# Two-layer transformer trunk with pooling, GQA and MLA branches and gated FFN

A Trainium2 kernel in Tile, and a series of changes to it. Each change is traced through the code, then its result is given.

Each of two layers normalises its input, projects it, runs a pooling, a GQA and an MLA branch, merges them through gates, and ends with an output projection and a gated FFN. Fp32 operands are split into float32r high and low halves, and `mm3` adds three TensorE passes per product in PSUM. Weights stream by DMA into `rawp` or "s" slots and are split into pairs from `hlp` or "s" slots, some units ahead of their use in `wnext`. ScalarE, VectorE and GpSimd do splits, softmax and norms in [P, 512] tiles, most of them from the 47 slots of tag "s". A host-side `Clock` decides the order in which instructions are traced, and the framework derives the semaphores from the reads and writes in that order.

## The inputs

The reference program's inputs, by name, type and shape:

~~~text
x: float32 [1, 512, 1024]
attn_norm_g: float32 [2, 1024]
w_in: float32 [2, 1024, 4768]
mla_q_norm_g: float32 [2, 256]
mla_w_uq: float32 [2, 256, 768]
mla_kv_norm_g: float32 [2, 128]
mla_w_ukv: float32 [2, 128, 1024]
mla_q_head_g: float32 [2, 96]
mla_k_head_g: float32 [2, 96]
gqa_q_head_g: float32 [2, 64]
gqa_k_head_g: float32 [2, 64]
pool_w: float32 [2, 4, 128, 128]
pool_scale: float32 [2, 512]
w_branch_mla: float32 [2, 512, 1024]
w_branch_gqa: float32 [2, 512, 1024]
w_branch_pool: float32 [2, 512, 1024]
w_out: float32 [2, 1024, 1024]
ffn_norm_g: float32 [2, 1024]
ffn_w_up: float32 [2, 1024, 5632]
ffn_conv_w: float32 [2, 3, 5632]
ffn_conv_b: float32 [2, 5632]
ffn_w_down: float32 [2, 2816, 1024]
~~~

## The kernel

This version passes the check below. Parts that the changes do not touch are left out, as marked.

~~~python
import heapq
from contextlib import ExitStack
import numpy as np
import concourse.bass as bass
import concourse.tile as tile
from concourse import mybir
from concourse._compat import with_exitstack
F32 = mybir.dt.float32
F32R = mybir.dt.float32r
I32 = mybir.dt.int32
AF = mybir.ActivationFunctionType
ALU = mybir.AluOpType
AX = mybir.AxisListType
PSUM = bass.MemoryType.PSUM
P = 128
T = 512
D = 1024
KC = D // P
L = 2
EPS = 1e-6
GRID_W = 64
D_FF = 2816
FC = D_FF // P
WINDOWS = (2, 4, 8, 16)
SLOT = 512
NSLOT = 47
WIDE = 528
NWIDE = 5
RAW = 3
ALONE = 8
EXTRA = (("q", 2, (2, 5)), ("n", 2, (6,)), ("v", 1, (2,)))
SOONER = {1: 4 * KC, 0: 7 * KC}
SPARE = KC
LAG = {2: 1, 1: 4, 0: 8}
PRO = 0.47
MID = 5
PRE_A = 16
PRE_B = 8
LA, LAP, LAF = 3, 4, 6
SIZES = (2, 5, 5, 5, 5)
PLACE = ((0, 1), (2, 3, 4, 5), (0, 1), (2, 3, 4, 5), (0, 1))
KEEP = 3
FORMS = ("11", "12", "1", "22", "2", "4", "3")
SPOTS = ("1", "2")
SKIP = (0, 2, 2, 2, 2)
FETCH = (30, 26, 22, 18)
NEXT = 8
EARLY = {0: (0,), 1: (1, 2), 2: (3,), 3: (4,), 4: (5,), 5: (6,)}
END = object()
RSQRT_BITS = 1597463007.0
SLACK = 35
PLAN = {"gqa": (-4.2, -1.0, -0.2, -0.6, 0.65, 2.411, 4.57, 32.003),
        "mla": (-6.2, -2.9, -1.0, -0.6, 0.64, 1.678, 1.82, 35.5)}
D_ROW, D_OUT, D_IN, D_LAT = 3.4, 3.2, 4.0, 9.0
D_SUM, D_FIRST = 2.0, (2.4, 2.4, 2.0, 2.4)
D_ISSUE, D_ADD = 0.9, 4.5
REST = 0.4
W_BIAS = 2.54
C_BIAS = 0.2
PRM_AG, PRM_FG, PRM_PS, PRM_CQ, PRM_CKV = 0, 8, 16, 20, 22
# ... lines 61 to 63 left out
PRM_B = PRM_W2 + 2 * FC
PRM_MQ = PRM_B + 2 * FC
NPRM = PRM_MQ + 2
C_ID, C_CG, C_SG, C_CM, C_SM, C_EDGE, C_GRP, C_SEL = 0, 128, 384, 640, 768, 896, 960, 1088
NCST = C_SEL + 16
def _order(br):
    r, lag = [], LAG[br]
    for m in range(KC + lag):
        r += [(k, pos.index(m)) for k, b, pos in EXTRA if b == br and m in pos]
        if m < KC:
            r.append(("g", m))
        if m >= lag:
            r.append(("b", m - lag))
    return r
WIDTHS = {"g": [T, T], "b": [T], "q": [384, 384], "n": [T], "v": [T]}
UNITS = {"g": KC, "b": 4, "q": 4, "n": 4, "v": 4}
def _widths():
    r = [384] * KC + [T] * 8 + [T] * KC + [288] * MID + [T] + [288] * (KC - MID)
    r = [("u" if KC + 3 <= n < KC + 6 else "p", wd) for n, wd in enumerate(r)]
    for br in (2, 1, 0):
        late = []
        for k, m in _order(br):
            added = k in "gb" and br == 0 or br == 1 and (k == "v" or k == "g" and 1 <= m <= 3)
            ws = [("u" if added else "p", wd) for wd in WIDTHS[k]]
            if k in "nv":
                late = ws
            else:
                r += ws[:1] + late + ws[1:]
                late = []
    return r + [("v", T)] * 6 + [("u", T)] * (2 * KC - 6)
def _groups():
    e = np.cumsum(SIZES)
    return [(int(b - n), int(b)) for n, b in zip(SIZES, e)]
def _dealt():
    starts = [len(SPOTS) * (c0 - SIZES[0]) + n for (c0, _), n in zip(_groups(), SKIP)]
    at = [0] * (len(SPOTS) * (FC - SIZES[0]))
    for g in range(1, len(SIZES)):
        a, n = starts[g], starts[g + 1 if g + 1 < len(SIZES) else g] - starts[g]
        units = KC * SIZES[g - 1]
        if not n:
            n = len(at) - a
            units -= KEEP * SIZES[g - 1]
        for s in range(n):
            at[a + s] = units * (s + 1) // n - units * s // n
    return at
def _ffn():
    toks, late, dealt = [], [], iter(_dealt())
    for g, (c0, c1) in enumerate(_groups()):
        for n, c in enumerate(range(c0, c1)):
            if g == 0:
                toks += [("u", c, 0), ("u", c, 1)]
                continue
            for f in FORMS:
                toks.append(("f", c, f))
                if f in SPOTS:
                    k = next(dealt)
                    toks += late[:k]
                    late = late[k:]
        late += [("d", g, m, i) for m in range(KC) for i in range(c1 - c0)]
    return toks + late
def _layer_units():
    r = _widths()
    for n in FETCH:
        r.insert(len(r) - n, ("next",))
    for tok in _ffn():
        if tok[0] == "u":
            r += [("u", T), ("p", T), ("next",)]
        elif tok[0] == "f":
            r.append(tok)
        elif (tok[2] * SIZES[tok[1]] + tok[3]) % 4 == 0:
            r.append(("u" if tok[1] < len(SIZES) - 1 and (tok[1] > 0 or tok[2] * SIZES[0] >= 0+4 * 2) else "p", T))
    return r
def _stream():
# ... lines 137 to 167 left out
    def __init__(self, gen, total):
        self.gen, self.total, self.done = gen, total, 0
# ... lines 170 to 175 left out
    def upto(self, target):
        while self.done < min(self.total, round(target)):
            self.step()
# ... lines 179 to 182 left out
class Clock:
    SEM = 0.15
    def __init__(self):
        self.now, self.n, self.heap, self.busy = 0.0, 0, [], False
        self.fin, self.free, self.ready = 0.0, {}, {}
        self.source = self.last = None
    def at(self, dt, fn):
        heapq.heappush(self.heap, (self.now + dt, self.n, fn))
        self.n += 1
# ... lines 192 to 196 left out
    def pop(self):
        t, _, fn = heapq.heappop(self.heap)
        keep, self.now = self.now, t
        busy, self.busy = self.busy, True
        self.fin = t
        fn()
        self.busy = busy
        self.now = keep
    def to(self, t):
        if self.busy:
            return
        while self.heap and self.heap[0][0] <= max(t, self.now):
            self.pop()
        self.now = max(t, self.now)
    def done(self, *key):
        self.ready[key] = self.fin + self.SEM
    def need(self, *keys):
        for k in keys:
            while k not in self.ready:
                self.pop()
            self.to(self.ready[k])
    def has(self, *keys):
        return all(self.ready.get(k, 1e9) <= self.now for k in keys)
    def chain(self, *steps, after=0.2):
        def go(n, source=None):
            if n == len(steps):
                return
            keys, fn = steps[n] if isinstance(steps[n], tuple) else ((), steps[n])
            late = [self.ready.get(k, self.now + 0.5) for k in keys]
            if late and max(late) > self.now:
                self.at(max(late) - self.now, lambda: go(n))
                return
            self.fin, self.source, self.last = self.now, source, None
            fn()
            source, self.source = self.last, None
            self.at(max(0.0, self.fin - self.now), lambda: go(n + 1, source))
        self.at(after, lambda: go(0))
    def drain(self):
        while self.heap:
            self.pop()
class Engine:
    TABLE = {AF.Exp: 2, AF.Tanh: 2, AF.Silu: 3}
    def __init__(self, ck, eng, kind):
        self.ck, self.eng, self.kind, self.table = ck, eng, kind, 0
# ... lines 241 to 245 left out
    def activation(self, out, in_, func, **k):
        t = self.TABLE.get(func)
        if t and t != self.table and not (t == 2 and func is AF.Tanh and self.table == 3):
            self.table = t
            self.ck.took(self.kind, 1.28)
        self._count(out, 0.00084, 0.09 + 0.09 * (len(k) > 0))
        return self.eng.activation(out, in_, func, **k)
    def _two(self, out, *a):
        self._count(out, *((0.14, 0.1) if ALU.pow in a else (0.002145, 0.127) if self.kind == "Pool" else (0.00105, 0.07)))
    def tensor_tensor(self, out, *a):
        self._two(out, *a)
        return self.eng.tensor_tensor(out, *a)
    def scalar_tensor_tensor(self, out, *a):
        self._two(out)
        return self.eng.scalar_tensor_tensor(out, *a)
    def tensor_reduce(self, out, in_, *a, **k):
        self._two(in_)
        return self.eng.tensor_reduce(out, in_, *a, **k)
    def tensor_scalar(self, out, *a):
        self._count(out, *((0.0043, 0.2) if self.kind == "Pool" else (0.00055, 0.07)))
        return self.eng.tensor_scalar(out, *a)
    def tensor_copy(self, out, in_, psum=False):
        self._count(out, 0.00105 if psum else 0.00053, 0.07)
        return self.eng.tensor_copy(out, in_)
    def reciprocal(self, out, in_):
        self._count(out, 0.0084, 0.07)
        return self.eng.reciprocal(out, in_)
    def transpose(self, out, in_):
        self._two(out)
        return self.eng.transpose(out, in_)
    def memset(self, out, v):
        self._count(out, 0.0003, 0.06)
        return self.eng.memset(out, v)
@with_exitstack
def trunk(ctx: ExitStack, tc: tile.TileContext, x, w, prm, gb, cst, out):
# ... lines 281 to 284 left out
    V, A, G = Engine(ck, nc.vector, "DVE"), Engine(ck, nc.scalar, "ACT"), Engine(ck, nc.gpsimd, "Pool")
    PE, SY = nc.tensor, nc.sync
    cp = ctx.enter_context(tc.tile_pool(name="cp", bufs=1))
    rawp = ctx.enter_context(tc.tile_pool(name="rawp", bufs=RAW))
    hlp = ctx.enter_context(tc.tile_pool(name="hlp", bufs=LA + 3))
    mp = ctx.enter_context(tc.tile_pool(name="mp", bufs=4))
    sp = ctx.enter_context(tc.tile_pool(name="sp", bufs=NSLOT))
    wp = ctx.enter_context(tc.tile_pool(name="wp", bufs=NWIDE))
    sm = ctx.enter_context(tc.tile_pool(name="sm", bufs=2))
    pp = ctx.enter_context(tc.tile_pool(name="pp", bufs=1, space=PSUM))
    dp = ctx.enter_context(tc.tile_pool(name="dp", bufs=1, space=bass.MemoryType.DRAM))
    uid = [0]
    def slot(name, dt=F32):
        uid[0] += 1
        t = sp.tile([P, SLOT], dt, tag="s", name=f"{name}_{uid[0]}")
        return t
    def wide(name):
        uid[0] += 1
        return wp.tile([P, WIDE], F32, tag="w", name=f"{name}_{uid[0]}")
    def small(name, shape, dt=F32, bufs=2):
        uid[0] += 1
        t = sm.tile(shape, dt, tag=name, name=f"{name}_{uid[0]}", bufs=bufs)
        return t
    nbank = {"acc": 2, "S": 1, "ST": 2, "AV": 2, "mi": 1}
    banks = {k: [0.0] * n for k, n in nbank.items()}
    def ps(tag):
        while not banks[tag]:
            ck.pop()
        ck.to(heapq.heappop(banks[tag]))
        uid[0] += 1
        t = pp.tile([P, T], F32, tag=tag, name=f"ps_{tag}_{uid[0]}", bufs=nbank[tag])
        return t
# ... lines 317 to 321 left out
    def free(tag):
        heapq.heappush(banks[tag], ck.fin + ck.SEM)
    def f(ap):
        return ap.bitcast(F32)
# ... lines 326 to 332 left out
    def w_dma():
        i = st["dma"]
        t = rawp.tile([P, 1024], F32, tag="raw", name=f"raw{i}") if kinds[i] == 0 else slot("raw")
# ... lines 336 to 339 left out
    def w_until(i):
        while st["dma"] <= min(i, len(swidth) - 1):
            w_dma()
    def w_more():
        while st["dma"] < len(swidth) and held[kinds[st["dma"]]] < room[kinds[st["dma"]]]:
            w_dma()
# ... lines 346 to 353 left out
    def pair(j, own=False):
        if own:
            return slot("fh", F32R), slot("fl", F32R)
        return (hlp.tile([P, T], F32R, tag="wh", name=f"wh{j}"), hlp.tile([P, T], F32R, tag="wl", name=f"wl{j}"))
# ... lines 358 to 391 left out
    def w_early(n):
# ... lines 393 to 395 left out
        w_form(j, units[j][0], units[j][1], True)
    def w_form(j, form, pi, own=False):
        sl = [pieces[pi + n][0] for n in range(4)]
        w_until(sl[3])
# ... lines 400 to 433 left out
    def w_ahead(j):
        while st["split"] <= min(j, len(units) - 1):
            w_split()
    def wnext():
        j = st["use"]
        kinds_ = [units[min(j + i, len(units) - 1)][0] for i in (0, LAP, LAF)]
        n = LAF if kinds_[2] != "p" and any(k not in "puv" for k in kinds_) else LAP if "u" in kinds_[:2] else LA
        w_ahead(j + n if j > LA else j)
        st["use"] += 1
        need(("w", j))
        return halves.pop(j)
    def mm(o, lhsT, rhs, start, stop, again=False):
        PE.matmul(o, lhsT=lhsT, rhs=rhs, start=start, stop=stop, skip_group_check=again)
        n = rhs.shape[-1]
        ck.to(ck.now + (n / 2400.0 + 0.0133 if st["ffn"] else max(0.107, n / 2370.0)))
    def turn(o, src):
        PE.transpose(o, src, ident)
        ck.to(ck.now + 0.107)
    def mm3(o, lh, ll, rh, rl, start, stop, again=False):
        mm(o, lh, rh, start, False, again)
        mm(o, lh, rl, False, False, again)
        mm(o, ll, rh, False, stop, again)
    XM = cp.tile([P, KC, T], F32, tag="XM", name="XM")
    HH = cp.tile([P, KC, T], F32R, tag="HH", name="HH")
    HL = cp.tile([P, KC, T], F32R, tag="HL", name="HL")
    unit = cp.tile([P, P], F32R, tag="unit", name="unit")
    C = cp.tile([P, NCST], F32, tag="C", name="C")
    xsp = dp.tile([KC, P, T], F32, tag="xsp", name="xsp")
    ident = C[:, C_ID:C_ID + P]
    mhalf = cp.tile([P, 1], F32, tag="mhalf", name="mhalf")
    keep = cp.tile([P, 1], F32, tag="keep", name="keep")
    prms = []
    for l in range(L):
        t = cp.tile([P, NPRM], F32, tag=f"prm{l}", name=f"prm{l}")
        prms.append(t)
    def split(hi, lo, src, scale=None, eng=None):
        steps = []
        if scale is None:
# ... lines 472 to 477 left out
    def norm_steps(gen, kc, g, sq):
# ... lines 479 to 481 left out
        def hi():
            A.activation(hh, xk, AF.Copy, scale=g)
            if sq is not None:
                A.activation(t[:, :T], xk, AF.Square)
        def lo():
            V.scalar_tensor_tensor(hl, xk, g, f(hh), ALU.mult, ALU.subtract)
            done("H", gen, kc)
# ... lines 489 to 492 left out
        return [hi, lo, add]
    def rsqrt_steps(a, n, key, eng=None):
        if n == 8:
            return [lambda: G.tensor_tensor(a, a, bc(mhalf, [P, 8]), ALU.pow), lambda: done(*key)]
        y = small("y0", [P, 32])[:, :n]
        t = small("yt", [P, 32])[:, :n]
        def newton(to):
            eng.tensor_tensor(t, y, a, ALU.mult)
            eng.tensor_tensor(t, t, y, ALU.mult)
            eng.tensor_scalar(t, t, -0.5, 1.5, ALU.mult, ALU.add)
            eng.tensor_tensor(to, t, y, ALU.mult)
        def guess():
            V.tensor_scalar(y.bitcast(I32), a.bitcast(I32), -0.5, RSQRT_BITS, ALU.mult, ALU.add)
        return [guess, *[lambda to=to: newton(to) for to in (y, y, a)], lambda: done(*key)]
    def norm_begin(gen, sq):
        t, part = slot("sqT"), small("prt", [P, 16])
        parts[gen] = part
        chain(([("sq", gen, kc) for kc in range(KC)], lambda: V.transpose(t[:, :T], sq[:, :T])),
              lambda: V.tensor_reduce(part, t[:, :T].rearrange("p (j r) -> p j r", r=32), AX.X, ALU.add),
              lambda: done("prt", gen), after=0.0)
    def norm_finish(gen, out, force=False):
        if gen not in parts or not (force or ck.ready.get(("prt", gen), 1e9) + D_FIRST[gen] <= ck.now):
            return
# ... lines 516 to 520 left out
        def mean():
            V.tensor_scalar(a, s2[:, :16], 1.0 / D, EPS, ALU.mult, ALU.add)
            free("S")
# ... lines 524 to 527 left out
        def rows():
            V.transpose(rbc[:, :T].rearrange("p (j r) -> p j r", r=32), bc(a.unsqueeze(2), [P, 16, 32]))
            done("rbc", gen)
        chain(mean, lambda: G.tensor_tensor(a, a, bc(mhalf, [P, 16]), ALU.pow), tokens, rows, after=0.3)
    def copy(out, in_, psum=True, bias=C_BIAS):
        n = 1
        for d in out.shape[1:]:
            n *= d
        act = max(ck.now, ck.free.get("ACT", 0.0)) + 0.09 + 0.00084 * n
        dve = max(ck.now, ck.free.get("DVE", 0.0)) + 0.07 + (0.00105 if psum else 0.00053) * n
        if dve + bias < act:
            V.tensor_copy(out, in_, psum)
        else:
            A.activation(out, in_, AF.Copy)
    parts = {}
    def bc(ap, shape):
        return ap.to_broadcast(shape)
    def rope_steps(dst, src, cs, sn, shape, half, eng2, eng=None):
        hold = []
        def parts():
            t2 = slot("rp2")
            n = 1
# ... lines 550 to 564 left out
    def layer(l, sq, xsrc):
        pr = prms[l]
        G1, G2 = 2 * l, 2 * l + 1
        def col(i):
            return pr[:, i:i + 1]
        MQ, MK = [[mp.tile([P, 4, 4, 96], F32, tag="m", name=f"{n}{l}{g}") for g in range(2)] for n in ("MQ", "MK")]
        gt = slot("gb")
        at(0.5 if l else 8.0, lambda: SY.dma_start(gt[:, :512], gb[l].partition_broadcast(P)))
        tabs = [slot("tabg"), slot("tabg")]
        tabm = slot("tabm")
        gcol = small("gcol", [P, 1], bufs=1)
        def tables():
            V.tensor_tensor(gcol[0:96], pr[0:96, PRM_MQ:PRM_MQ + 1], pr[0:96, PRM_MQ + 1:PRM_MQ + 2], ALU.mult)
            V.tensor_scalar(gcol[0:64], gcol[0:64], 96.0 ** -0.5, None, ALU.mult)
            V.memset(gcol[96:128], 1.0)
            V.tensor_scalar(gt[:, 0:128], gt[:, 0:128], 64.0 ** -0.5, None, ALU.mult)
            V.tensor_scalar(gt[:, 256:384], gt[:, 256:384], 96.0 ** -0.5, None, ALU.mult)
            for tb, o in zip(tabs, (0, 128)):
                for i, c0 in ((0, C_CG), (1, C_SG)):
                    G.tensor_tensor(
                        tb[:, 256 * i:256 * i + 256].rearrange("p (b f) -> p b f", b=4),
                        C[:, c0:c0 + 256].rearrange("p (b f) -> p b f", b=4),
                        bc(gt[:, None, o + 64 * i:o + 64 * i + 64], [P, 4, 64]), ALU.mult)
            for n, (o, c0) in enumerate(((256 + 64, C_CM), (352, C_SM), (384 + 64, C_CM), (480, C_SM))):
                G.tensor_tensor(
                    tabm[:, 128 * n:128 * n + 128].rearrange("p (b f) -> p b f", b=4),
                    C[:, c0:c0 + 128].rearrange("p (b f) -> p b f", b=4),
                    bc(gt[:, None, o:o + 32], [P, 4, 32]), ALU.mult)
        if l:
            at(8.0, tables)
        else:
            chain(([("rt", G1)], tables), after=20.0)
        def tok_major(banks, wd, between=None):
            for kc in range(KC):
                if between and kc == MID:
                    between()
                wh, wl = wnext()
                need(("H", G1, kc))
                if st["use"] <= 2:
                    order = ((HH, wh), (HH, wl), (HL, wh)) if kc == 0 else ((HH, wh), (HL, wh), (HH, wl))
                    for n, (x_, w_) in enumerate(order):
                        for b in range(4):
                            mm(banks[b][:, :wd], x_[:, kc, b * P:b * P + P], w_[:, :wd], kc + n == 0, False)
                    continue
                for b in range(4):
                    bs = slice(b * P, b * P + P)
                    mm3(banks[b][:, :wd], HH[:, kc, bs], HL[:, kc, bs], wh[:, :wd], wl[:, :wd],
                        kc == 0, kc == KC - 1)
        def feat_major(acc, gen):
# ... lines 614 to 621 left out
        def run(gen):
            for _ in gen:
                pass
# ... lines 625 to 629 left out
        def rtok(b):
            return nrm["rt"][:, b:b + 1]
# ... lines 632 to 640 left out
        def lat_mean():
            for c0, n in ((0, 256), (1, 128)):
                V.tensor_scalar(ssc[:, :, c0:c0 + 1], ssc[:, :, c0:c0 + 1], 1.0 / n, EPS, ALU.mult, ALU.add)
# ... lines 644 to 697 left out
        def lat_turn():
            d = dp.tile([4, P, 384], F32, tag=f"dl{l}", name=f"dl{l}")
# ... lines 700 to 721 left out
        VG, KAB = [], []
# ... lines 723 to 726 left out
        for j in range(2):
            KAB.append((slot("ka", F32R), slot("kb", F32R)))
        def set_ones():
            for vh, _ in VG:
                V.memset(f(vh[:, :, 64:65]), 1.0)
            for _, kb in KAB:
                V.memset(f(kb[64:128, :T]), 1.0)
        at(14.0, set_ones)
        tok_major(gqb, T)
        gqo = [slot("gqr") for _ in range(4)]
        def gq_square(b):
            j = slot("gqs")
            A.activation(j[:, :T], gqb[b], AF.Square, scale=rtok(b))
            def sums():
                V.tensor_reduce(ssr[:, 8 * b:8 * b + 8], j[:, :T].rearrange("p (h f) -> p h f", f=64),
                                AX.X, ALU.add)
                done("gqs", l, b)
            chain(sums, after=ck.fin - ck.now + 0.1)
# ... lines 745 to 752 left out
        def gq_mean():
            G.tensor_scalar(ssr[:, 0:32], ssr[:, 0:32], 1.0 / 64, EPS, ALU.mult, ALU.add)
        def gq_token():
            s_ = ssr[:, 0:32].rearrange("p (b h) -> p b h", b=4)
            G.tensor_tensor(s_, s_, bc(nrm["rt"].unsqueeze(2), [P, 4, 8]), ALU.mult)
# ... lines 758 to 788 left out
        def heads(t):
            return t[:, :T].rearrange("p (b h f) -> p b h f", b=4, h=2)
        def gk_square():
            A.activation(kj[:, :T], gkn[:, :T], AF.Square)
        def gk_sum():
            V.tensor_reduce(ssr[:, 32:40], kj[:, :T].rearrange("p (h f) -> p h f", f=64), AX.X, ALU.add)
            V.tensor_scalar(ssr[:, 32:40], ssr[:, 32:40], 1.0 / 64, EPS, ALU.mult, ALU.add)
# ... lines 796 to 804 left out
            def lo():
                V.scalar_tensor_tensor(vh[:, :, 65:P], src[:, :, 1:64], rtok(b), f(vh[:, :, 1:64]), ALU.mult,
                                       ALU.subtract)
                V.scalar_tensor_tensor(v0, src[:, :, 0], rtok(b), f(vh[:, :, 0]), ALU.mult, ALU.subtract)
                free(ktags[b])
                done("vg", l, b)
# ... lines 811 to 813 left out
        def gk_turn():
# ... lines 815 to 817 left out
            def hi():
                for j in range(2):
                    ka, kb = KAB[j]
                    js = slice(64 * j, 64 * j + 64)
                    A.activation(ka[0:64, :T], kT[js], AF.Copy)
                    A.activation(ka[64:128, :T], f(ka[0:64, :T]), AF.Copy)
            def lo():
                for j in range(2):
                    ka, kb = KAB[j]
                    js = slice(64 * j, 64 * j + 64)
                    V.tensor_tensor(kb[0:64, :T], kT[js], f(ka[0:64, :T]), ALU.subtract)
                free("S")
                done("kab", l)
            chain(hi, lambda: at(2.2, lo))
        merged = {}
        def gates(br, okey, odst, mode):
# ... lines 834 to 843 left out
            def branch(m):
# ... lines 845 to 858 left out
                def add():
                    (V if mode == "last" else G).tensor_tensor(XM[:, m, :], XM[:, m, :], t[:, :T], ALU.add)
                def fin():
                    SY.dma_start(XM[:, m, :], xsrc[m])
                    done("mrg", l, m)
# ... lines 864 to 888 left out
        VM = {}
# ... lines 890 to 894 left out
        def rotary():
            G.tensor_tensor(kj_, krt, krt, ALU.mult)
# ... lines 897 to 913 left out
        def q_out(g, b, acc):
            j = slot("mqs")
            def copies():
                copy(MQ[g][:, b].rearrange("p h f -> p (h f)"), acc[:, :384])
                free("acc")
            def sums():
                V.tensor_reduce(ss[:, 0, g, b], j[:, :384].rearrange("p (h f) -> p h f", f=96), AX.X, ALU.add)
                done("ssq", l, g, b)
            chain(copies, lambda: A.activation(j[:, :384], MQ[g][:, b].rearrange("p h f -> p (h f)"), AF.Square), sums)
        def q_norm(g):
# ... lines 924 to 926 left out
            r2 = slot("rp2")[:, :T].rearrange("p (b h f) -> p b h f", b=4, h=4)
            def scale(p):
                bs = slice(2 * p, 2 * p + 2)
                G.tensor_tensor(q[:, bs], q[:, bs], bc(ss[:, 0, g, bs].unsqueeze(3), [P, 2, 4, 96]), ALU.mult)
            def part(o, i):
                G.tensor_tensor(r2[:, :, :, o:o + 16], qr[:, :, :, i:i + 16], bc(sn[:, :, :, o:o + 16], [P, 4, 4, 16]),
                                ALU.mult)
            return [lambda: scale(0), lambda: scale(1), lambda: part(0, 16), lambda: part(16, 0),
                    lambda: G.tensor_tensor(qr, qr, bc(cs, [P, 4, 4, 32]), ALU.mult),
                    lambda: G.tensor_tensor(qr, qr, r2, ALU.add), lambda: done("mq", l, g)]
        def make_n(g):
            wh, wl = wnext()
            need(("latT", l, 2))
            lh, ll = lat[2]
            for b in range(4):
                if b:
                    yield
                acc = ps("acc")
                one_block(acc, lh, ll, wh, wl, b)
                n_out(b, acc)
            lat.append((slot("cph", F32R), slot("cpl", F32R)))
            def by_keys():
                for o, src in zip(lat[3], lat[2]):
                    A.activation(o[:, :T].rearrange("p (i b t) -> p i b t", i=4, b=4),
                                 f(src[:, :T]).rearrange("p (b i t) -> p i b t", i=4, b=4), AF.Copy)
                done("latp", l)
            chain(by_keys, after=2.0)
            def sums():
                for i in range(2):
                    G.tensor_tensor(ss[:, 1, i], ss[:, 1, i], bc(kss.unsqueeze(2), [P, 4, 4]), ALU.add)
                G.tensor_scalar(ss[:, 1], ss[:, 1], 1.0 / 96, EPS, ALU.mult, ALU.add)
            chain(([("krr", l), *[("ssn", l, b) for b in range(4)]], sums),
                  *rsqrt_steps(ss[:, 1].rearrange("p g b c -> p (g b c)"), 32, ("ssm", l), G),
                  *[z for i in range(2) for z in k_norm(i)])
        def one_block(acc, lh, ll, wh, wl, b):
            bs = slice(b * P, b * P + P)
            mm3(acc, lh[:, bs], ll[:, bs], wh[:, :T], wl[:, :T], True, True)
        def n_out(b, acc):
            j = slot("mns")
            parts = [(MK[g][:, b, :, 0:64], slice(256 * g, 256 * g + 256)) for g in range(2)]
            def copies():
                for k, s in parts:
                    copy(k, acc[:, s].rearrange("p (h f) -> p h f", h=4))
                free("acc")
            def squares():
                for k, s in parts:
                    A.activation(j[:, s].rearrange("p (h f) -> p h f", h=4), k, AF.Square)
            def sums():
                V.tensor_reduce(ss[:, 1, :, b], j[:, :T].rearrange("p (g h f) -> p g h f", g=2, h=4), AX.X, ALU.add)
                done("ssn", l, b)
            chain(copies, squares, sums)
        def k_norm(g):
            k = MK[g]
            def nope(p):
                bs = slice(2 * p, 2 * p + 2)
                G.tensor_tensor(k[:, bs, :, 0:64], k[:, bs, :, 0:64], bc(ss[:, 1, g, bs].unsqueeze(3), [P, 2, 4, 64]),
                                ALU.mult)
            def rope():
                G.tensor_tensor(k[:, :, :, 64:96], bc(krr[:, :, None, :], [P, 4, 4, 32]),
                                bc(ss[:, 1, g].unsqueeze(3), [P, 4, 4, 32]), ALU.mult)
            return [([("krr", l)], rope), lambda: nope(0), lambda: nope(1), lambda: done("mk", l, g)]
        def make_v(g):
            wh, wl = wnext()
            need(("latp", l))
            lh, ll = lat[3]
            for b in range(4):
                if b:
                    yield
                acc = ps("acc")
                one_block(acc, lh, ll, wh, wl, b)
                v_out(b, acc)
        def v_out(b, acc):
            vs = []
            for g in range(2):
                v = slot("vm", F32R)
                vh = v[:, :T].rearrange("p (h f) -> p h f", f=P)
                G.memset(f(vh[:, :, 64:65]), 1.0)
                v0 = vm0[:, b, 4 * g:4 * g + 4]
                VM[b, g] = (vh, v0)
                vs.append((vh, v0, acc[:, 256 * g:256 * g + 256].rearrange("p (h f) -> p h f", f=64)))
            def hi():
                for vh, _, src in vs:
                    copy(vh[:, :, 0:64], src)
            def lo():
                for vh, v0, src in vs:
                    V.tensor_tensor(vh[:, :, 65:P], src[:, :, 1:64], f(vh[:, :, 1:64]), ALU.subtract)
                for vh, v0, src in vs:
                    V.tensor_tensor(v0, src[:, :, 0], f(vh[:, :, 0]), ALU.subtract)
                free("acc")
                done("vm", l, b, 0)
                done("vm", l, b, 1)
            chain(hi, lo)
        mla_make.update(q=make_q, n=make_n, v=make_v)
        turned = {}
        def block_turn(what, h, srcs, n):
            tr, to = slot("tr"), slot("tf")
            turned[what, h] = to
            d = dp.tile([P, P * n], F32, tag=f"d{what}{l}{h}", name=f"d{what}{l}{h}")
            o = tr[:, :P * n].rearrange("p (j b t) -> p b j t", j=n, b=4)
# ... lines 1026 to 1028 left out
            def put():
                SY.dma_start(d, tr[:, :P * n])
                ck.fin = ck.now + D_OUT
            def get():
                for j in range(n):
                    SY.dma_start(to[32 * j:32 * j + 32, :T].rearrange("f (i c) -> f i c", i=4),
                                 d.rearrange("(i f) (j c) -> j f i c", i=4, j=n)[j])
                ck.fin = ck.now + D_IN
                if n == 3:
                    G.memset(to[96:128, :T], 1.0 if what == "tk" else 0.0)
                done(what, l, h)
            return turn_blocks, put, get
        def mla_turn(what, h):
            m = (MQ if what == "tq" else MK)[h // 4]
            chain(([("mq" if what == "tq" else "mk", l, h // 4)], lambda: None),
                  *block_turn(what, h, [(0, 4, m[:, :, h % 4, :])], 3), after=0.0)
        def attention(kind, fill, okey, odst):
            gqa = kind == "gqa"
            hs, ot = {}, []
            def key(*k):
                return (kind, l) + k
            def t_q(h):
                if gqa:
                    return t_pair(h) if h % 2 == 0 else None
                s = hs.setdefault(h, {})
                need(("tq", l, h))
                qf = turned.pop(("tq", h))
                qa, qb = s["qa"], s["qb"] = slot("qa", F32R), slot("qb", F32R)
                def lo():
                    G.tensor_tensor(qb[:, :T], qf[:, :T], f(qa[:, :T]), ALU.subtract)
                    done(*key("q", h))
                chain(lambda: A.activation(qf[:, :T], qf[:, :T], AF.Copy, scale=gcol),
                      lambda: A.activation(qa[:, :T], qf[:, :T], AF.Copy), lo, after=0.0)
            def t_pair(h):
                if h:
                    need(("tp", l, h))
                    tp = turned.pop(("tp", h))[:, :T]
                else:
                    tp = ps("mi")
                    for b in range(4):
                        need(("gqn", l, b))
                        turn(tp[:, b * P:b * P + P], gqo[b][:, :P])
                need(("kab", l))
                steps = []
                for i in range(2):
                    s = hs[h + i] = {}
                    s["ka"], s["kb"] = KAB[h // 4]
                    qa, qb = s["qa"], s["qb"] = slot("qa", F32R), slot("qb", F32R)
                    own, other = slice(64 * i, 64 * i + 64), slice(64 - 64 * i, P - 64 * i)
                    def hi(qa=qa, qb=qb, own=own):
                        V.memset(f(qb[64:128, :T]), 0.0)
                        A.activation(qa[own, :T], tp[own], AF.Copy)
                    def lo(i=i, qa=qa, qb=qb, own=own, other=other):
                        (G if h else V).tensor_tensor(qa[other, :T], tp[own], f(qa[own, :T]), ALU.subtract)
                        if i == 1 and h == 0:
                            free("mi")
                        A.activation(qb[0:64, :T], qa[own, :T], AF.Copy)
                        done(*key("q", h + i))
                    steps.append((hi, lo))
                chain(steps[0][0], steps[1][0], steps[0][1], steps[1][1])
# ... lines 1089 to 1096 left out
            def t_k(h):
                if gqa:
                    return
                s = hs.setdefault(h, {})
                need(("tk", l, h))
                kf = turned.pop(("tk", h))
                ka, kb = s["ka"], s["kb"] = slot("kh", F32R), slot("kl", F32R)
                def hi():
                    A.activation(ka[:, :T], kf[:, :T], AF.Copy)
                    done(*key("kh", h))
                def lo():
                    G.tensor_tensor(kb[:, :T], kf[:, :T], f(ka[:, :T]), ALU.subtract)
                    done(*key("kl", h))
                chain(hi, lo, after=0.0)
            def s_max(h, b):
                s = hs[h]
                need(key("q", h))
                if not gqa:
                    need(key("kh", h))
                if b == 0:
                    s["nm"] = small("nm", [P, 4], F32R)
                sc = ps("S")
                mm(sc, s["qa"][:, b * P:b * P + P], s["ka"][:, :T], True, True)
                def red():
                    V.tensor_reduce(s["nm"][:, b:b + 1], sc, AX.X, ALU.max, negate=True)
                    free("S")
                def row():
                    (SY, SY, SY, nc.scalar)[b].dma_start(
                        f((s["qb"][64:65] if gqa else s["qa"][96:97])[:, b * P:b * P + P]), f(s["nm"][:, b:b + 1]))
                    if b == 3:
                        ck.fin = ck.now + D_ROW
                        done(*key("m", h))
                chain(red, row)
            def probs(h, k):
                s = hs[h]
                need(key("m", h), key("q", h))
                if not gqa:
                    need(key("kl", h))
                tag = soonest("ST", "mi")
                sc = ps(tag)
                kb_ = slice(k * P, k * P + P)
                if gqa:
                    mm(sc, s["ka"][:, kb_], s["qa"][:, :T], True, False)
                    mm(sc, s["kb"][:, kb_], s["qb"][:, :T], False, True)
                else:
                    mm(sc, s["kb"][:, kb_], s["qa"][:, :T], True, False)
                    mm(sc, s["ka"][:, kb_], s["qb"][:, :T], False, False)
                    mm(sc, s["ka"][:, kb_], s["qa"][:, :T], False, True)
                ph, pl = slot("ph", F32R), slot("pl", F32R)
                s["p", k] = (ph, pl)
                def ex():
                    A.activation(sc, sc, AF.Exp)
                def hi():
                    copy(ph[:, :T], sc)
                    done(*key("ph", h, k))
                def lo():
                    V.tensor_tensor(pl[:, :T], sc, f(ph[:, :T]), ALU.subtract)
                    done(*key("pl", h, k))
                def rest():
                    if k == 0:
                        s["t"] = slot("vt", F32R)
                        A.activation(s["t"][:, :T], sc, AF.Copy, scale=vals(h, k)[1])
                    else:
                        t = s["t"][:, :T]
                        V.scalar_tensor_tensor(t, sc, vals(h, k)[1], f(t),
                                               ALU.mult, ALU.add)
                    free(tag)
                    if k == 3:
                        done(*key("t", h))
                chain(ex, hi, lo, ([("vg", l, k) if gqa else ("vm", l, k, h // 4)], rest))
# ... lines 1167 to 1189 left out
            def o_out(h):
# ... lines 1191 to 1195 left out
                def in_order(o, src):
# ... lines 1197 to 1199 left out
                    A.activation(o, src, AF.Copy)
                def copies():
                    in_order(sums[js, :T], s["av"][64:128])
                    in_order(raw[js, :T], s["av"][0:64])
                    free("AV")
# ... lines 1205 to 1238 left out
            def stretch(p):
                return p if p > 0 else PRO * p
# ... lines 1241 to 1261 left out
            for pos, fn, args in plan:
                spare = SPARE if gqa and not (args[0] == 7 and fn in (av_hi, av_lo, av_rest)) else 0
                target = f0 + (fill.total - f0) * min(1.0, (stretch(pos) - stretch(first)) / (end - stretch(first)))
                fill.upto(min(target, fill.total - spare))
                while fill.done < min(target + SLACK, fill.total - spare) and waiting(fn, *args) and fill.step():
                    pass
                fn(*args)
            fill.finish()
        ogqa, omla = {}, {}
        def units(br):
            return sum(UNITS[k] for k, _ in _order(br))
        rest = {br: Filler(gates(br, *a), units(br)) for br, a in ((1, ("og", ogqa, "add")), (0, ("om", omla, "last")))}
# ... lines 1274 to 1306 left out
        def build_forms(q):
# ... lines 1308 to 1310 left out
            def whole():
                for k, z in ((2 * q, a), (2 * q + 1, b)):
                    V.tensor_scalar(z, XM[:, k, :], col(PRM_FG + k), None, ALU.mult)
            def sums():
                V.tensor_tensor(t[0][:, lo], a[:, hi], a[:, lo], ALU.subtract)
                V.tensor_tensor(t[1][:, lo], b[:, hi], a[:, hi], ALU.subtract)
                V.tensor_tensor(t[0][:, hi], b[:, hi], t[0][:, lo], ALU.subtract)
                V.tensor_tensor(t[1][:, hi], b[:, lo], t[0][:, hi], ALU.subtract)
# ... lines 1319 to 1353 left out
        for n in range(4):
            t = mp.tile([P, 3, T], F32R, tag="m", name=f"act{l}{n}")
# ... lines 1356 to 1380 left out
            def prod():
                V.tensor_tensor(a[:, :T], a[:, :T], gated.pop(c)[:, :T], ALU.mult)
            return steps + [([("gate", l, c)], prod), *split(ah, al, a[:, :T]), lambda: done("act", l, c)]
        def plain(c, part):
# ... lines 1385 to 1394 left out
            u = slot("u")
            def scale():
                V.tensor_tensor(u[:, :T], acc, fin["rbc"][:, :T], ALU.mult)
                free(tag)
            chain(([("rbc", G2)], scale), *convolve(c, part, u))
        quad = {}
        def product(c, name):
# ... lines 1402 to 1422 left out
            lo, hi = slice(0, 256), slice(256, 512)
            def aside(dst, key, tag=None):
                def go():
                    copy(dst, o, bias=0.4)
# ... lines 1427 to 1430 left out
            def add(dst, other, tag=None):
# ... lines 1432 to 1435 left out
                return go
            def scale(t):
                return [([("rbc", G2)], lambda: V.tensor_tensor(t[:, :T], t[:, :T], fin["rbc"][:, :T], ALU.mult))]
            if name == "11":
# ... lines 1440 to 1454 left out
        state = {}
        def half(n, kc, wh, wl):
            ts = slice(256 * n, 256 * n + 256)
            c0, c1 = groups[-1]
# ... lines 1459 to 1536 left out
    def square(kc, t):
        A.activation(t[:, :T], XM[:, kc, :], AF.Square)
        done("sqt", kc)
# ... lines 1540 to 1553 left out
def _blocks(wm, kcs):
    n = wm.shape[1]
    return wm.reshape(kcs, P, n).transpose(1, 0, 2).reshape(P, kcs * n)
def _cut(a):
    return [a[:, c:c + T] for c in range(0, a.shape[1], T)]
def _pack_weights(i):
    res = []
    for l in range(L):
        cq, ckv, kr, gq, gk, gv, pool, gate = np.split(
            i["w_in"][l], np.cumsum([256, 128, 32, 512, 128, 128, 512]), axis=1)
        def rows(*parts):
            wm = np.concatenate(parts, axis=1)
            return [wm[kc * P:kc * P + P] for kc in range(KC)]
# ... lines 1567 to 1575 left out
        for br in (2, 1, 0):
            for k, m in _order(br):
                c = slice(m * P, m * P + P)
                if k == "g":
                    a, b = _cut(_blocks(gate[:, br * D:(br + 1) * D][:, c], KC))
                    res += [a] + late + [b]
                    late = []
                elif k == "b":
                    res += _cut(_blocks(wb[br][:, c], 4))
                elif k == "q":
                    res += [uq[kc * P:kc * P + P, m * 384:m * 384 + 384] for kc in range(2)]
                else:
                    c = slice(0, 64) if k == "n" else slice(64, P)
                    late = [ukv[:, :, c].reshape(P, T)]
        for m in range(KC):
            res += _cut(_blocks(i["w_out"][l][:, m * P:m * P + P], KC))
        up, dn = i["ffn_w_up"][l], i["ffn_w_down"][l]
# ... lines 1593 to 1615 left out
    def cols(v):
        return v.reshape(L, -1, P).transpose(0, 2, 1)
    def ones_after(v):
        return np.concatenate([v[:, :64], np.ones((L, 64), np.float32)], axis=1)
# ... lines 1620 to 1624 left out
    def swap(v):
        n = v.shape[1] // 2
        return np.concatenate([v[:, n:], v[:, :n]], axis=1)
# ... lines 1628 to 1637 left out
    def tok(a):
        return a.astype(np.float32).reshape(4, P, rot).transpose(1, 0, 2).reshape(P, 4 * rot)
# ... lines 1640 to 1654 left out
def kernel(**inputs):
# ... lines 1656 to 1667 left out
    aps = {n: nc.dram_tensor(n, a.shape, mybir.dt.from_np(a.dtype), kind="ExternalInput").ap()
           for n, a in arrays.items()}
    aps["out"] = nc.dram_tensor("out", (KC, P, T), F32, kind="ExternalOutput").ap()
# ... lines 1671 to 1676 left out
~~~

## The check

Each version is built for the chip and then run in the instruction-level simulator with its race detector on. The run must end, and the outputs must be finite and agree with the reference within bounds. A version can fail by a data race (a PSUM bank conflict among them), a semaphore race, a deadlock, NaN or inf, wrong values, a read of memory that it has not written, or a refusal by the build. The simulator fills memory that was never written with NaN and refuses most reads of bytes that still belong to an earlier tile. Tile gives a tile its slot at its first write; tiles of one tag take their slots in the order in which the code first writes them, while other ready work may be reordered; a deadlock over slots is found when the kernel is built.

## Change 1, to the kernel above

~~~diff
--- before.py
+++ after.py
@@ -28,7 +28,7 @@
 NWIDE = 5
 RAW = 3
 ALONE = 8
-EXTRA = (("q", 2, (2, 5)), ("n", 2, (6,)), ("v", 1, (2,)))
+EXTRA = (("q", 2, (2, 5)), ("n", 2, (6, 7)), ("v", 1, (1, 3)))
 SOONER = {1: 4 * KC, 0: 7 * KC}
 SPARE = KC
 LAG = {2: 1, 1: 4, 0: 8}
@@ -49,8 +49,8 @@
 END = object()
 RSQRT_BITS = 1597463007.0
 SLACK = 35
-PLAN = {"gqa": (-4.2, -1.0, -0.2, -0.6, 0.65, 2.411, 4.57, 32.003),
-        "mla": (-6.2, -2.9, -1.0, -0.6, 0.64, 1.678, 1.82, 35.5)}
+PLAN = {"gqa": (-4.2, -1.0, -0.2, -0.3, 0.65, 2.411, 4.57, 32.003),
+        "mla": (-6.2, -2.9, -1.0, -0.4, 0.64, 1.678, 1.82, 35.5)}
 D_ROW, D_OUT, D_IN, D_LAT = 3.4, 3.2, 4.0, 9.0
 D_SUM, D_FIRST = 2.0, (2.4, 2.4, 2.0, 2.4)
 D_ISSUE, D_ADD = 0.9, 4.5
@@ -75,8 +75,8 @@
         if m >= lag:
             r.append(("b", m - lag))
     return r
-WIDTHS = {"g": [T, T], "b": [T], "q": [384, 384], "n": [T], "v": [T]}
-UNITS = {"g": KC, "b": 4, "q": 4, "n": 4, "v": 4}
+WIDTHS = {"g": [T, T], "b": [T], "q": [384, 384], "n": [256], "v": [256]}
+UNITS = {"g": KC, "b": 4, "q": 4, "n": 2, "v": 2}
 def _widths():
     r = [384] * KC + [T] * 8 + [T] * KC + [288] * MID + [T] + [288] * (KC - MID)
     r = [("u" if KC + 3 <= n < KC + 6 else "p", wd) for n, wd in enumerate(r)]
@@ -938,12 +938,14 @@
             wh, wl = wnext()
             need(("latT", l, 2))
             lh, ll = lat[2]
-            for b in range(4):
-                if b:
+            for p in range(2):
+                if p:
                     yield
                 acc = ps("acc")
-                one_block(acc, lh, ll, wh, wl, b)
-                n_out(b, acc)
+                two_blocks(acc, lh, ll, wh, wl, p)
+                n_out(g, p, acc)
+            if g == 0:
+                return
             lat.append((slot("cph", F32R), slot("cpl", F32R)))
             def by_keys():
                 for o, src in zip(lat[3], lat[2]):
@@ -955,26 +957,24 @@
                 for i in range(2):
                     G.tensor_tensor(ss[:, 1, i], ss[:, 1, i], bc(kss.unsqueeze(2), [P, 4, 4]), ALU.add)
                 G.tensor_scalar(ss[:, 1], ss[:, 1], 1.0 / 96, EPS, ALU.mult, ALU.add)
-            chain(([("krr", l), *[("ssn", l, b) for b in range(4)]], sums),
+            chain(([("krr", l), *[("ssn", l, i, p) for i in range(2) for p in range(2)]], sums),
                   *rsqrt_steps(ss[:, 1].rearrange("p g b c -> p (g b c)"), 32, ("ssm", l), G),
                   *[z for i in range(2) for z in k_norm(i)])
-        def one_block(acc, lh, ll, wh, wl, b):
-            bs = slice(b * P, b * P + P)
-            mm3(acc, lh[:, bs], ll[:, bs], wh[:, :T], wl[:, :T], True, True)
-        def n_out(b, acc):
+        def two_blocks(acc, lh, ll, wh, wl, p):
+            for b in (2 * p, 2 * p + 1):
+                bs, os = slice(b * P, b * P + P), slice((b % 2) * 256, (b % 2) * 256 + 256)
+                mm3(acc[:, os], lh[:, bs], ll[:, bs], wh[:, :256], wl[:, :256], True, True)
+        def n_out(g, p, acc):
             j = slot("mns")
-            parts = [(MK[g][:, b, :, 0:64], slice(256 * g, 256 * g + 256)) for g in range(2)]
+            bs = slice(2 * p, 2 * p + 2)
             def copies():
-                for k, s in parts:
-                    copy(k, acc[:, s].rearrange("p (h f) -> p h f", h=4))
+                copy(MK[g][:, bs, :, 0:64], acc.rearrange("p (b h f) -> p b h f", b=2, h=4))
                 free("acc")
-            def squares():
-                for k, s in parts:
-                    A.activation(j[:, s].rearrange("p (h f) -> p h f", h=4), k, AF.Square)
             def sums():
-                V.tensor_reduce(ss[:, 1, :, b], j[:, :T].rearrange("p (g h f) -> p g h f", g=2, h=4), AX.X, ALU.add)
-                done("ssn", l, b)
-            chain(copies, squares, sums)
+                V.tensor_reduce(ss[:, 1, g, bs], j[:, :T].rearrange("p (b h f) -> p b h f", b=2, h=4), AX.X, ALU.add)
+                done("ssn", l, g, p)
+            chain(copies, lambda: A.activation(j[:, :T].rearrange("p (b h f) -> p b h f", b=2, h=4),
+                                               MK[g][:, bs, :, 0:64], AF.Square), sums)
         def k_norm(g):
             k = MK[g]
             def nope(p):
@@ -989,21 +989,22 @@
             wh, wl = wnext()
             need(("latp", l))
             lh, ll = lat[3]
-            for b in range(4):
-                if b:
+            for p in range(2):
+                if p:
                     yield
                 acc = ps("acc")
-                one_block(acc, lh, ll, wh, wl, b)
-                v_out(b, acc)
-        def v_out(b, acc):
+                two_blocks(acc, lh, ll, wh, wl, p)
+                v_out(g, p, acc)
+        def v_out(g, p, acc):
             vs = []
-            for g in range(2):
+            for i in range(2):
+                b = 2 * p + i
                 v = slot("vm", F32R)
                 vh = v[:, :T].rearrange("p (h f) -> p h f", f=P)
                 G.memset(f(vh[:, :, 64:65]), 1.0)
                 v0 = vm0[:, b, 4 * g:4 * g + 4]
                 VM[b, g] = (vh, v0)
-                vs.append((vh, v0, acc[:, 256 * g:256 * g + 256].rearrange("p (h f) -> p h f", f=64)))
+                vs.append((vh, v0, acc[:, 256 * i:256 * i + 256].rearrange("p (h f) -> p h f", f=64)))
             def hi():
                 for vh, _, src in vs:
                     copy(vh[:, :, 0:64], src)
@@ -1013,8 +1014,8 @@
                 for vh, v0, src in vs:
                     V.tensor_tensor(v0, src[:, :, 0], f(vh[:, :, 0]), ALU.subtract)
                 free("acc")
-                done("vm", l, b, 0)
-                done("vm", l, b, 1)
+                done("vm", l, 2 * p, g)
+                done("vm", l, 2 * p + 1, g)
             chain(hi, lo)
         mla_make.update(q=make_q, n=make_n, v=make_v)
         turned = {}
@@ -1586,7 +1587,7 @@
                     res += [uq[kc * P:kc * P + P, m * 384:m * 384 + 384] for kc in range(2)]
                 else:
                     c = slice(0, 64) if k == "n" else slice(64, P)
-                    late = [ukv[:, :, c].reshape(P, T)]
+                    late = [ukv[:, 4 * m:4 * m + 4, c].reshape(P, 256)]
         for m in range(KC):
             res += _cut(_blocks(i["w_out"][l][:, m * P:m * P + P], KC))
         up, dn = i["ffn_w_up"][l], i["ffn_w_down"][l]
~~~

The change splits the MLA n and v projections by head group, each with 256-wide weights and two token blocks per acc bank, and shifts two PLAN offsets. Two things are to be checked: whether the second block's start=True in two_blocks leaves the first block's finished columns of acc intact, and whether _order, _widths and _pack_weights lay these weights in the order make_n(g) and make_v(g) call wnext.

`acc` is a [P, T] F32 tile, 2 KiB per partition, so one PSUM bank. `two_blocks` issues the three matmuls of block 2p into columns 0 to 255, then those of block 2p + 1 into columns 256 to 511. By the PSUM page of the Trainium skill a starting matmul clears the bank's has_written bits and leaves its data. No matmul of block 2p follows that clear, so its finished sums stay, and the second block overwrites only its own 256 columns.

`_order(2)` emits ("n", 0) right before ("g", 6) and ("n", 1) right before ("g", 7). `_order(1)` emits ("v", 0) before ("g", 1) and ("v", 1) before ("g", 3). `_widths` and `_pack_weights` both keep the single 256-wide unit in `late` and lay it between the two units of that gate.

Index m selects heads `4 * m:4 * m + 4`, and `make_n(g)` and `make_v(g)` each call `wnext` once for group g. Two groups by two pairs give the four "ssn" keys that `sums` awaits and all eight "vm" keys. Only group 1 appends lat[3].

Verdict: it passes the check.

Result: the version passed the check.

## Change 2, on top of change 1

~~~diff
--- before.py
+++ after.py
@@ -1046,6 +1046,7 @@
         def attention(kind, fill, okey, odst):
             gqa = kind == "gqa"
             hs, ot = {}, []
+            kd = P if gqa else 96
             def key(*k):
                 return (kind, l) + k
             def t_q(h):
@@ -1056,10 +1057,10 @@
                 qf = turned.pop(("tq", h))
                 qa, qb = s["qa"], s["qb"] = slot("qa", F32R), slot("qb", F32R)
                 def lo():
-                    G.tensor_tensor(qb[:, :T], qf[:, :T], f(qa[:, :T]), ALU.subtract)
+                    G.tensor_tensor(qb[0:96, :T], qf[0:96, :T], f(qa[0:96, :T]), ALU.subtract)
                     done(*key("q", h))
-                chain(lambda: A.activation(qf[:, :T], qf[:, :T], AF.Copy, scale=gcol),
-                      lambda: A.activation(qa[:, :T], qf[:, :T], AF.Copy), lo, after=0.0)
+                chain(lambda: A.activation(qf[0:96, :T], qf[0:96, :T], AF.Copy, scale=gcol[0:96]),
+                      lambda: A.activation(qa[0:96, :T], qf[0:96, :T], AF.Copy), lo, after=0.0)
             def t_pair(h):
                 if h:
                     need(("tp", l, h))
@@ -1076,8 +1077,7 @@
                     s["ka"], s["kb"] = KAB[h // 4]
                     qa, qb = s["qa"], s["qb"] = slot("qa", F32R), slot("qb", F32R)
                     own, other = slice(64 * i, 64 * i + 64), slice(64 - 64 * i, P - 64 * i)
-                    def hi(qa=qa, qb=qb, own=own):
-                        V.memset(f(qb[64:128, :T]), 0.0)
+                    def hi(qa=qa, own=own):
                         A.activation(qa[own, :T], tp[own], AF.Copy)
                     def lo(i=i, qa=qa, qb=qb, own=own, other=other):
                         (G if h else V).tensor_tensor(qa[other, :T], tp[own], f(qa[own, :T]), ALU.subtract)
@@ -1103,10 +1103,11 @@
                 kf = turned.pop(("tk", h))
                 ka, kb = s["ka"], s["kb"] = slot("kh", F32R), slot("kl", F32R)
                 def hi():
-                    A.activation(ka[:, :T], kf[:, :T], AF.Copy)
+                    G.memset(f(ka[96:97, :T]), 1.0)
+                    A.activation(ka[0:96, :T], kf[0:96, :T], AF.Copy)
                     done(*key("kh", h))
                 def lo():
-                    G.tensor_tensor(kb[:, :T], kf[:, :T], f(ka[:, :T]), ALU.subtract)
+                    G.tensor_tensor(kb[0:96, :T], kf[0:96, :T], f(ka[0:96, :T]), ALU.subtract)
                     done(*key("kl", h))
                 chain(hi, lo, after=0.0)
             def s_max(h, b):
~~~

The change limits the MLA query and key splits to partitions 0 to 95, sets ka[96:97] to one, drops the zeroing of qb[64:128] in t_pair and defines kd. Two things are to be checked: whether every partition of qa, qb, ka and kb that the matmuls in probs contract over is written, and whether qa[96:97] holds a written value when s_max reads qa.

For GQA, `lo` in `t_pair` writes `qb[0:64, :T]` and the `row` DMAs write `s["qb"][64:65]`. The removed memset was the only writer of partitions 65 to 127. `s_max` reads just `qa` and `ka`, whose two 64-partition halves are both filled. The second matmul of `probs`, `mm(sc, s["kb"][:, kb_], s["qb"][:, :T], False, True)`, contracts over all 128 partitions. It reads 63 rows of `qb` that this tile never wrote, in a recycled slot of tag "s", and is refused there. On a chip `kb[64:128]` is 1.0, so the stale rows would be summed into every exponent.

In MLA, `t_q` fills `qa` on partitions 0 to 95. Row 96 comes only from `row`, which follows the reduction of the very product that reads it, and rows 97 to 127 have no writer; `kd` limits no matmul. This second fault is met later: GQA attention runs first.

Verdict: it reads memory that it has not written, or goes out of bounds.

Result: the version read memory that it had not written, or went out of bounds.

~~~text
RuntimeError: Attempt to read data for sbuf tensor qb_153_1248 (id: 248) accessed memory that's potentially conflicting with
  - mxl_90_667 (line 299, id: 147)
~~~

## Change 3, on top of change 1

This one passes the check and is taken as given; a later change starts from it.

~~~diff
--- before.py
+++ after.py
@@ -41,8 +41,8 @@
 PLACE = ((0, 1), (2, 3, 4, 5), (0, 1), (2, 3, 4, 5), (0, 1))
 KEEP = 3
 FORMS = ("11", "12", "1", "22", "2", "4", "3")
-SPOTS = ("1", "2")
-SKIP = (0, 2, 2, 2, 2)
+SPOTS = ("22", "2", "4")
+SKIP = (0, 3, 3, 3, 3)
 FETCH = (30, 26, 22, 18)
 NEXT = 8
 EARLY = {0: (0,), 1: (1, 2), 2: (3,), 3: (4,), 4: (5,), 5: (6,)}
~~~

## Change 4, on top of change 1

~~~diff
--- before.py
+++ after.py
@@ -600,11 +600,10 @@
                     between()
                 wh, wl = wnext()
                 need(("H", G1, kc))
-                if st["use"] <= 2:
-                    order = ((HH, wh), (HH, wl), (HL, wh)) if kc == 0 else ((HH, wh), (HL, wh), (HH, wl))
-                    for n, (x_, w_) in enumerate(order):
+                if st["use"] == 1:
+                    for n, (x_, w_) in enumerate(((HH, wh), (HL, wh), (HH, wl))):
                         for b in range(4):
-                            mm(banks[b][:, :wd], x_[:, kc, b * P:b * P + P], w_[:, :wd], kc + n == 0, False)
+                            mm(banks[b][:, :wd], x_[:, kc, b * P:b * P + P], w_[:, :wd], n == 0, False)
                     continue
                 for b in range(4):
                     bs = slice(b * P, b * P + P)
@@ -730,7 +729,7 @@
             for vh, _ in VG:
                 V.memset(f(vh[:, :, 64:65]), 1.0)
             for _, kb in KAB:
-                V.memset(f(kb[64:128, :T]), 1.0)
+                V.memset(f(kb[64:65, :T]), 1.0)
         at(14.0, set_ones)
         tok_major(gqb, T)
         gqo = [slot("gqr") for _ in range(4)]
@@ -820,7 +819,7 @@
                     ka, kb = KAB[j]
                     js = slice(64 * j, 64 * j + 64)
                     A.activation(ka[0:64, :T], kT[js], AF.Copy)
-                    A.activation(ka[64:128, :T], f(ka[0:64, :T]), AF.Copy)
+                    V.tensor_copy(ka[64:128, :T], ka[0:64, :T])
             def lo():
                 for j in range(2):
                     ka, kb = KAB[j]
@@ -1035,8 +1034,6 @@
                     SY.dma_start(to[32 * j:32 * j + 32, :T].rearrange("f (i c) -> f i c", i=4),
                                  d.rearrange("(i f) (j c) -> j f i c", i=4, j=n)[j])
                 ck.fin = ck.now + D_IN
-                if n == 3:
-                    G.memset(to[96:128, :T], 1.0 if what == "tk" else 0.0)
                 done(what, l, h)
             return turn_blocks, put, get
         def mla_turn(what, h):
~~~

The change keeps the three-pass order in tok_major for the first unit only, sets ones in kb[64:65] alone, copies ka's upper half on VectorE, and drops the memset of to[96:128]. Two things are to be checked: whether partitions 96 to 127 of qf and kf are written before t_q and t_k read them, and whether kb[65:128] is written before probs contracts over it.

`get` fills `to[32 * j:32 * j + 32, :T]` for j = 0 to 2, which is partitions 0 to 95. The removed memset was the writer of 96 to 127. `t_q` reads `qf[:, :T]` and `t_k` reads `kf[:, :T]` on all 128, so 32 rows are unwritten, and row 96 of `ka`, meant to be the ones that multiply the negated maximum, would be wrong on a chip too. This belongs to MLA, and GQA attention comes first.

In GQA, `kb` gets rows 0 to 63 from `lo` in `gk_turn` and row 64 from `set_ones`. Rows 65 to 127 have no writer. The second matmul of `probs`, `mm(sc, s["kb"][:, kb_], s["qb"][:, :T], False, True)`, contracts over 128 partitions and is refused on those 63 rows of `kb`. On a chip this particular read would do no harm with finite stale bytes, because `V.memset(f(qb[64:128, :T]), 0.0)` leaves zeros opposite them.

Verdict: it reads memory that it has not written, or goes out of bounds.

Result: the version read memory that it had not written, or went out of bounds.

~~~text
RuntimeError: Attempt to read data for sbuf tensor kb_79_597 (id: 129) accessed memory that's potentially conflicting with
  - raw_6_119 (line 299, id: 19)
~~~

## Change 5, on top of change 3

~~~diff
--- before.py
+++ after.py
@@ -1117,17 +1117,15 @@
                 if b == 0:
                     s["nm"] = small("nm", [P, 4], F32R)
                 sc = ps("S")
-                mm(sc, s["qa"][:, b * P:b * P + P], s["ka"][:, :T], True, True)
+                mm(sc, s["qa"][:, b:T:4], s["ka"][:, :T], True, True)
                 def red():
                     V.tensor_reduce(s["nm"][:, b:b + 1], sc, AX.X, ALU.max, negate=True)
                     free("S")
                 def row():
-                    (SY, SY, SY, nc.scalar)[b].dma_start(
-                        f((s["qb"][64:65] if gqa else s["qa"][96:97])[:, b * P:b * P + P]), f(s["nm"][:, b:b + 1]))
-                    if b == 3:
-                        ck.fin = ck.now + D_ROW
-                        done(*key("m", h))
-                chain(red, row)
+                    nc.scalar.dma_start(f((s["qb"][64:65] if gqa else s["qa"][96:97])[:, :T]), f(s["nm"]))
+                    ck.fin = ck.now + D_ROW
+                    done(*key("m", h))
+                chain(red, *[row] * (b == 3))
             def probs(h, k):
                 s = hs[h]
                 need(key("m", h), key("q", h))
~~~

The change makes s_max take every fourth query column and sends the four columns of nm to the row with one DMA after the last block. Two things are to be checked: whether nm read partition by partition gives the maxima in the token order of the row in qb or qa, and whether all four reductions and the s_max reads of that row precede the DMA.

One `s_max` call feeds columns b, b + 4, up to b + 508 of `qa` as the stationary operand, so partition p of `sc` is query column 4p + b. `red` stores that column's negated maximum in `s["nm"]` at [p, b]. The DMA source is [128, 4]; read partition by partition, its element 4p + b belongs to column 4p + b. The destination is a single partition with 512 contiguous elements, so position equals column, which is the order in which `probs` reads `[:, :T]`. Both sides are viewed as F32, so no cast falls on the scalar queue.

`nbank` gives tag "S" one bank. `ps("S")` for the next block pops the clock until the previous `red` has called `free("S")`, so the reductions of blocks 0, 1 and 2 are traced before block 3's matmul. Block 3's chain then runs `red` and `row` in turn.

The DMA is therefore traced after the four writers of `nm` and after the four matmuls that, in MLA, read row 96 of `qa`. The framework's semaphores hold it behind both, and `probs` needs key "m", set after it.

Verdict: it passes the check.

Result: the version passed the check.
